# A change to a kernel

A Trainium2 kernel in Tile. Each change is traced through the code before it is run; then its result is given, and at the end why.

## The inputs

From the reference program:

~~~python
D_MODEL = 1024
BATCH = 1
SEQ = 512
DEPTH = 1
N_MEM = 256
GRID_W = 64
HY_W = 512
NA_HEADS = 8
NA_HEAD_DIM = 64
NA_W = NA_HEADS * NA_HEAD_DIM
NA_WIN_ROWS = 8
NA_WIN_COLS = 16
SC_W = 512
XA_HEADS = 4
XA_HEAD_DIM = D_MODEL // XA_HEADS
D_FF = 2816
HY_ORDER = 2
HY_EMB = 33
HY_HIDDEN = 64
HY_FAST_DECAY = 0.3
HY_SLOW_DECAY = 1.5
HY_TARGET = 1e-2
N_BRANCH = 3
EPS = 1e-6
PROJ_W = 3 * HY_W + 3 * NA_W + 3 * SC_W + N_BRANCH * D_MODEL
kernel_name = "hybrid_hyena_natten_shortconv_encoder"
_drawn_inputs = setup_inputs
def setup_inputs(seed: int = 0) -> dict:
    key = jax.random.key(seed)
    ks = jax.random.split(key, 24)
    def nrm(k, shape, scale):
        return jax.random.normal(k, shape, jnp.float32) * scale
    return {
        "x": nrm(ks[0], (BATCH, SEQ, D_MODEL), 1.0),
        "mem": nrm(ks[1], (BATCH, N_MEM, D_MODEL), 1.0),
        "norm_gains": 1.0 + nrm(ks[2], (DEPTH, 6, D_MODEL), 0.05),
        "mem_norm": 1.0 + nrm(ks[3], (DEPTH, D_MODEL), 0.05),
        "w_in": nrm(ks[4], (DEPTH, D_MODEL, PROJ_W), D_MODEL ** -0.5),
        "gate_bias": nrm(ks[5], (DEPTH, N_BRANCH, D_MODEL), 0.02),
        "hy_short_w": nrm(ks[6], (DEPTH, 3, 3 * HY_W), 3 ** -0.5),
        "hy_w1": nrm(ks[7], (DEPTH, HY_EMB, HY_HIDDEN), HY_EMB ** -0.5),
        "hy_b1": nrm(ks[8], (DEPTH, HY_HIDDEN), 0.02),
        "hy_w2": nrm(ks[9], (DEPTH, HY_HIDDEN, HY_HIDDEN), HY_HIDDEN ** -0.5),
        "hy_b2": nrm(ks[10], (DEPTH, HY_HIDDEN), 0.02),
        "hy_w3": nrm(ks[11], (DEPTH, HY_HIDDEN, 2 * HY_ORDER * HY_W), 0.05 * HY_HIDDEN ** -0.5),
        "hy_freq": 1.0 + nrm(ks[12], (DEPTH, 2, HY_HIDDEN), 0.05),
        "hy_bias": nrm(ks[13], (DEPTH, HY_ORDER, HY_W), 0.1),
        "na_rpb": nrm(ks[14], (DEPTH, NA_HEADS, 2 * NA_WIN_ROWS - 1, 2 * NA_WIN_COLS - 1), 0.02),
        "sc_conv_w": nrm(ks[15], (DEPTH, 3, SC_W), 3 ** -0.5),
        "w_branch": nrm(ks[16], (DEPTH, N_BRANCH, HY_W, D_MODEL), HY_W ** -0.5),
        "w_out": nrm(ks[17], (DEPTH, D_MODEL, D_MODEL), D_MODEL ** -0.5),
        "xa_wq": nrm(ks[18], (DEPTH, D_MODEL, D_MODEL), D_MODEL ** -0.5),
        "xa_wkv": nrm(ks[19], (DEPTH, D_MODEL, 2 * D_MODEL), D_MODEL ** -0.5),
        "xa_wo": nrm(ks[20], (DEPTH, D_MODEL, D_MODEL), D_MODEL ** -0.5),
        "ffn_up": nrm(ks[21], (DEPTH, D_MODEL, 2 * D_FF), D_MODEL ** -0.5),
        "ffn_conv": nrm(ks[22], (DEPTH, 3, 2 * D_FF), 3 ** -0.5),
        "ffn_down": nrm(ks[23], (DEPTH, D_FF, D_MODEL), D_FF ** -0.5),
    }
def setup_inputs(seed=0):
    import zlib
    import numpy as np
    out = dict(_drawn_inputs(seed))
    spreads = {}
    factors = {'gate_bias': 8.0, 'hy_b1': 8.0, 'hy_b2': 8.0, 'hy_freq': 8.0, 'na_rpb': 26.761}
    for name, (base, spread) in spreads.items():
        noise = np.random.default_rng([zlib.crc32(name.encode()), seed]).standard_normal(out[name].shape)
        drawn = base * np.exp(spread * noise) if base else spread * noise
        out[name] = __import__('jax').numpy.asarray(drawn.astype(out[name].dtype))
    for name, factor in factors.items():
        out[name] = (out[name] * factor).astype(out[name].dtype)
    return out
~~~

## The kernel

This version passes the check below. Parts that the changes do not touch are left out, as marked.

~~~python
from contextlib import ExitStack
from itertools import islice
import concourse.bass as bass
from concourse import mybir
F32 = mybir.dt.float32
F32R = mybir.dt.float32r
ACT = mybir.ActivationFunctionType
ALU = mybir.AluOpType
AX = mybir.AxisListType
PSUM = bass.MemoryType.PSUM
P = 128
L = 512
D = 1024
M = 256
KD = D // P
CH = 512
FF = 2816
KF = FF // P
EPS = 1e-6
PI = 3.1415925
GM = 0
GB = GM + 8
HYW = GB + 24
SCW = HYW + 36
FFW = SCW + 12
NCOL = FFW + 132
def f(ap):
    return ap.bitcast(F32)
def rev(ap):
    pat = [list(q) for q in ap.ap]
    step, n = pat[-1]
    pat[-1] = [-step, n]
    return bass.AP(ap.tensor, ap.offset + (n - 1) * step, pat)
def shaped(ap, offset, *dims):
    return bass.AP(ap.tensor, ap.offset + offset, [list(ap.ap[0])] + [list(q) for q in dims])
class Trunk:
    def __init__(self, ctx, tc, d, dump=None):
        self.ctx, self.tc, self.nc, self.d = ctx, tc, tc.nc, d
        self.dump = dump or (lambda *a: None)
        self.little = ctx.enter_context(tc.tile_pool(name="little", bufs=1))
        self.base = ctx.enter_context(tc.tile_pool(name="base", bufs=1))
        self.dram = ctx.enter_context(tc.tile_pool(name="scratch", bufs=1, space=bass.MemoryType.DRAM))
        self.psum = ctx.enter_context(tc.tile_pool(name="psum", bufs=1, space=PSUM))
    def pool(self, name, **kw):
        return self.tc.tile_pool(name=name, bufs=1, reuse_waits="tile", **kw)
    def mm_bank(self):
        return self.psum.tile([P, 512], F32, tag="mm", bufs=4, name="mm")
    def aux_bank(self):
        return self.psum.tile([P, 512], F32, tag="aux", bufs=4, name="aux")
    def tmp(self, tag, shape=(P, 512), bufs=2, dtype=F32):
        return self.little.tile(list(shape), dtype, tag=tag, bufs=bufs, name=tag)
    def high(self, out, in_, scale=1.0):
        self.nc.scalar.activation(out=out, in_=in_, func=ACT.Copy, bias=0.0, scale=scale)
    def low(self, out, in_, high, eng=None):
        (eng or self.nc.vector).tensor_tensor(out=out, in0=in_, in1=f(high), op=ALU.subtract)
    def split(self, out_h, out_l, in_, eng=None):
        self.high(out_h, in_)
        self.low(out_l, in_, out_h, eng)
    def mm3(self, out, a, b, first, last):
        (ah, al), (bh, bl) = a, b
        mm = self.nc.tensor.matmul
        mm(out, ah, bh, start=first, stop=False)
        mm(out, ah, bl, start=False, stop=False)
        mm(out, al, bh, start=False, stop=last)
    def block(self, src):
        h = self.base.tile([P, 1024], F32R, tag="wh", bufs=4, name="wh")
        lo = self.base.tile([P, 1024], F32R, tag="wl", bufs=4, name="wl")
        self.load_split(h[:], lo[:], src)
        return h, lo
    def block_parts(self, src):
        raw, h, lo = (self.base.tile([P, 1024], t, tag=tag, bufs=n, name=tag) for tag, t, n in
                      (("wr", F32, 3), ("wh", F32R, 4), ("wl", F32R, 4)))
        for c in self.HALVES:
            self.nc.sync.dma_start(out=raw[:, c], in_=src[:, c])
            self.split(h[:, c], lo[:, c], raw[:, c])
            yield h, lo
    def load_raw(self, src):
        raw = self.base.tile([P, 1024], F32, tag="wr", bufs=3, name="wr")
        self.nc.sync.dma_start(out=raw[:], in_=src)
        return raw
    def load_split(self, h, lo, src, eng=None):
        self.split(h, lo, self.load_raw(src)[:], eng)
    def colvec(self, c):
        return self.cols[:, c : c + 1]
    WARM = 10
    def first_constants(self):
        nc, b = self.nc, self.little
        self.ones = b.tile([P, P], F32, name="ones")
        nc.vector.memset(self.ones[:], 1.0)
        self.high(self.aux_bank()[:, 0:8], self.ones[:, 0:8])
        ps = self.aux_bank()
        for i in range(self.WARM):
            nc.tensor.matmul(ps[:, :P], self.ones[:], self.ones[:], start=i == 0, stop=i == self.WARM - 1)
        self.gain0 = b.tile([P, KD], F32, name="gain0")
        nc.sync.dma_start(out=self.gain0[:], in_=self.d["gain0"])
    def constants(self):
        nc, b, d = self.nc, self.little, self.d
        self.cols = b.tile([P, NCOL], F32, name="cols")
        nc.sync.dma_start(out=self.cols[:], in_=d["cols"])
        self.ident = b.tile([P, P], F32, name="ident")
        nc.sync.dma_start(out=self.ident[:], in_=d["ident"])
        self.eps = b.tile([P, 33], F32, name="eps")
        nc.vector.memset(self.eps[:, 0:1], EPS)
    def rstd(self, ssq, n):
        nc, v = self.nc, self.nc.vector
        m, q, r = (self.tmp("rstd" + s, (P, 4), bufs=2)[:, :n] for s in "mqr")
        v.tensor_scalar(out=m, in0=ssq, scalar1=1.0 / D, scalar2=EPS, op0=ALU.mult, op1=ALU.add)
        nc.scalar.activation(out=q, in_=m, func=ACT.Sqrt)
        v.reciprocal(out=r, in_=q)
        v.tensor_tensor(out=q, in0=r, in1=r, op=ALU.mult)
        v.tensor_tensor(out=q, in0=q, in1=m, op=ALU.mult)
        v.tensor_scalar(out=q, in0=q, scalar1=-0.5, scalar2=1.5, op0=ALU.mult, op1=ALU.add)
        v.tensor_tensor(out=r, in0=r, in1=q, op=ALU.mult)
        return r
    def token_squares(self, tot, n):
        ps = self.aux_bank()
        nt, last = n // P, len(tot) - 1
        for j in range(nt):
            for i, t in enumerate(tot):
                self.nc.tensor.matmul(ps[:, j : j + 1], t[:, j * P : (j + 1) * P], self.ones[:, 0:1],
                                      start=j == i == 0, stop=j == nt - 1 and i == last)
        return ps
    def token_rstd(self, pool, ssq, n):
        nc = self.nc
        nt = n // P
        r = self.rstd(ssq[:, :nt], nt)
        bc = self.aux_bank()
        dg = pool.tile([P, nt, P], F32, name="diag")
        nc.vector.tensor_tensor(out=dg[:], in0=shaped(self.ident[:], 0, [0, nt], [1, P]), in1=shaped(r, 0, [1, nt], [0, P]),
                                op=ALU.mult)
        nc.tensor.matmul(bc[:, :n], self.ones[:], dg[:].rearrange("p a b -> p (a b)"), start=True, stop=True)
        return bc, r
    def load_feature(self, pool, src, n, k):
        raw = pool.tile([P, n], F32, tag="nc_raw", bufs=KD, name="nc_raw")
        self.nc.sync.dma_start(out=raw[:], in_=src[:, k, :])
        return raw
    def squares(self, pool, raw, n, tot, square, add):
        sq = pool.tile([P, n], F32, tag="nc_sq", bufs=4, name="nc_sq")
        if square is self.nc.scalar:
            square.activation(out=sq[:], in_=raw[:], func=ACT.Square)
        else:
            square.tensor_tensor(out=sq[:], in0=raw[:], in1=raw[:], op=ALU.mult)
        if tot is not None:
            add.tensor_tensor(out=sq[:], in0=sq[:], in1=tot[:], op=ALU.add)
        return sq
    def normed(self, pool, keep, raw, bc, n, gcol, name):
        t = pool.tile([P, n], F32, tag="nc_sq", bufs=4, name="nc_t")
        self.nc.vector.scalar_tensor_tensor(out=t[:], in0=raw[:], scalar=self.colvec(gcol), in1=bc, op0=ALU.mult, op1=ALU.mult)
        h = keep.tile([P, n], F32R, tag=name + "h", bufs=KD, name=name + "h")
        lo = keep.tile([P, n], F32R, tag=name + "l", bufs=KD, name=name + "l")
        self.split(h[:], lo[:], t[:])
        return h, lo
    def norm_columns(self, pool, src, n, gcol, name, keep, out):
        raws, tot = [], None
        for k in range(KD):
            raws.append(self.load_feature(pool, src, n, k))
            tot = self.squares(pool, raws[k], n, tot, self.nc.scalar, self.nc.vector)
        yield
        bc, _ = self.token_rstd(pool, self.token_squares([tot[:]], n), n)
        out += zip(*[self.normed(pool, keep, raws[k], bc[:, :n], n, gcol + k, name) for k in range(KD)])
        yield
    def open_input(self, pn, pf, keep, ahead, small):
        nc = self.nc
        eh, el, raws = [], [], []
        def feature():
            k = len(raws)
            raws.append(self.load_feature(pn, self.d["xt"], L, k))
            g = self.gain0[:, k : k + 1]
            h = pf.tile([P, L], F32R, tag="h" + "ab"[k // 4], bufs=4, name="eh")
            lo = pf.tile([P, L], F32R, tag="l" + "ab"[k // 4], bufs=4, name="el")
            self.high(h[:], raws[k][:], g)
            nc.vector.scalar_tensor_tensor(out=lo[:], in0=raws[k][:], scalar=g, in1=f(h[:]), op0=ALU.mult, op1=ALU.subtract)
            eh.append(h)
            el.append(lo)
        banks = [self.mm_bank() for _ in range(4)]
        ws = []
        def part(b, ks):
            h, lo = ws[b]
            for k in ks:
                c = slice(k * P, (k + 1) * P)
                self.mm3(banks[b][:], (h[:, c], lo[:, c]), (eh[k][:], el[k][:]), k == 0, k == KD - 1)
        first = self.block_parts(ahead[0])
        feature()
        ws.append(next(first))
        feature()
        next(first)
        feature()
        ws.append(self.block(ahead[1]))
        feature()
        ws.append(self.block(ahead[2]))
        for k in range(4, KD):
            feature()
        small()
# ... lines 194 to 199 left out
        next(sine)
        for k in range(4, KD):
            for b in range(3):
                part(b, (k,))
        tot = None
        for k in range(KD):
            tot = self.squares(pn, raws[k], L, tot, nc.scalar, nc.vector)
        part(3, range(4))
        ssq = self.token_squares([tot[:]], L)
        part(3, range(4, 6))
        bc, r = self.token_rstd(pn, ssq, L)
        part(3, range(6, KD))
        next(sine)
        scale = pf.tile([P, L], F32, name="scale")
        nc.vector.tensor_copy(out=scale[:], in_=bc[:])
        self.token_scale = pf.tile([P, P], F32, name="token_scale")
        nc.vector.tensor_copy(out=self.token_scale[:, 0:4], in_=r)
        def scaled(b):
            t = self.tap() if b == 3 else pf.tile([P, L], F32, tag="scaled", bufs=3, name="scaled")
            nc.vector.tensor_tensor(out=t[:], in0=banks[b][:], in1=scale[:], op=ALU.mult)
            return t
        def norm(k):
            t = pn.tile([P, L], F32, tag="nc_sq", bufs=4, name="nc_t")
            nc.vector.scalar_tensor_tensor(out=t[:], in0=raws[k][:], scalar=self.gain0[:, k : k + 1], in1=scale[:],
                                           op0=ALU.mult, op1=ALU.mult)
            h = keep.tile([P, L], F32R, tag="xh", bufs=KD, name="xh")
            lo = keep.tile([P, L], F32R, tag="xl", bufs=KD, name="xl")
            self.split(h[:], lo[:], t[:])
            return h, lo
        return (eh, el), scaled, norm, sine
    def tap(self):
        return self.ht.tile([P, L], F32, tag="tap", bufs=1, name="tap")
    def project(self, src, x, n=L):
        h, lo = self.block(src) if isinstance(src, bass.AP) else src
        ps = self.mm_bank()
        for k in range(KD):
            c = slice(k * P, (k + 1) * P)
            self.mm3(ps[:, :n], (h[:, c], lo[:, c]), (x[0][k][:], x[1][k][:]), k == 0, k == KD - 1)
        return ps
    def projections(self, srcs, x):
        srcs = iter(srcs)
        ws = [self.block(src) for src in islice(srcs, 2)]
        yield
        while ws:
            ws += [self.block(src) for src in islice(srcs, 1)]
            yield self.project(ws.pop(0), x)
    def conv3(self, out, ps, col, spare=False):
        nc = self.nc
        w0, w1, w2 = col
        nc.scalar.activation(out=out, in_=ps, func=ACT.Copy, bias=0.0, scale=self.colvec(w1))
        nc.vector.scalar_tensor_tensor(
            out=out[:, 1:L], in0=ps[:, 0 : L - 1], scalar=self.colvec(w0), in1=out[:, 1:L], op0=ALU.mult, op1=ALU.add
        )
        if spare:
            t = self.tap()
            self.high(t[:, 1:L], ps[:, 1:L], self.colvec(w2))
            nc.gpsimd.tensor_tensor(out=out[:, 0 : L - 1], in0=out[:, 0 : L - 1], in1=t[:, 1:L], op=ALU.add)
        else:
            nc.vector.scalar_tensor_tensor(
                out=out[:, 0 : L - 1], in0=ps[:, 1:L], scalar=self.colvec(w2), in1=out[:, 0 : L - 1], op0=ALU.mult, op1=ALU.add
            )
    def sine(self, pool, ps, rows, bcol, fcol):
        nc, v = self.nc, self.nc.vector
        a, t, n = (pool.tile([P, CH], F32, tag=tag, bufs=b, name=tag)[:rows, :] for tag, b in (("hfa", 2), ("hfb", 2), ("dec", 2)))
        sm = self.small
        v.tensor_scalar(out=a, in0=ps, scalar1=sm[:rows, bcol : bcol + 1], scalar2=sm[:rows, fcol : fcol + 1],
                        op0=ALU.add, op1=ALU.mult)
        magic = 12582912.0
        v.tensor_scalar(out=t, in0=a, scalar1=0.15915494309189535, scalar2=magic, op0=ALU.mult, op1=ALU.add)
        v.tensor_scalar(out=n, in0=t, scalar1=-magic, scalar2=None, op0=ALU.add)
        for c in (6.28125, 0.0019353071795864769):
            v.scalar_tensor_tensor(out=a, in0=n, scalar=-c, in1=a, op0=ALU.mult, op1=ALU.add)
        v.tensor_scalar(out=t, in0=a, scalar1=PI, scalar2=-PI, op0=ALU.min, op1=ALU.max)
        nc.scalar.activation(out=n, in_=t, func=ACT.Sin)
        return n
    def filter_small(self, pool):
        d = self.d
        self.small = pool.tile([P, 64], F32, name="hysmall")
        self.z = pool.tile([P, CH], F32, tag="dec", bufs=2, name="z")
        self.w12 = pool.tile([33, 64], F32, name="w1"), pool.tile([64, P], F32, name="w2")
        for out, n in ((self.small[:, 0:4], "small"), (self.w12[0][:], "w1"), (self.w12[1][:], "w2")):
            self.nc.sync.dma_start(out=out, in_=d["hy_" + n])
        self.nc.sync.dma_start(out=self.z[:33, :], in_=d["z"])
    def filter_net(self, pool, keep):
        nc = self.nc
        w1, w2 = self.w12
        ps = self.aux_bank()
        nc.tensor.matmul(ps[:64, :], w1[:], self.z[:33, :], start=True, stop=True)
        h1 = self.sine(pool, ps[:64, :], 64, 0, 1)
        yield
        ps = self.aux_bank()
        nc.tensor.matmul(ps[:], w2[:], h1, start=True, stop=True)
        yield
        h2 = self.sine(pool, ps[:], P, 2, 3)
        hs = keep.tile([P, L], F32, tag="vx2", bufs=4, name="h2s")[:].bitcast(F32R)
        self.high(hs, h2)
        self.low(hs[64:, :], h2[64:, :], hs[64:, :])
        yield hs
    def filter_mats(self, pool):
        nc, d = self.nc, self.d
        mats = {}
        for n in ("cos", "sin"):
            h, lo = (pool.tile([P, 1024], F32R, name=n + s) for s in "hl")
            for c in self.HALVES:
                raw = pool.tile([P, CH], F32, tag="kt", bufs=4, name="raw")
                nc.sync.dma_start(out=raw[:], in_=d["hy_" + n][:, c])
                self.split(h[:, c], lo[:, c], raw[:], nc.gpsimd)
            mats[n] = tuple(q[:].rearrange("p (a b) -> p a b", a=4) for q in (h, lo))
        self.kd = self.dram.tile([2, 2, P, 8, 256], F32, name="kd")
        return mats
    def filter_taps(self, pool, hs, o):
        nc, d = self.nc, self.d
        w3a, w3b = (pool.tile([P, 1024], F32R, tag="w3" + n, bufs=1, name="w3" + n) for n in "ab")
        raw = self.load_raw(d["hy_w3"][o])
        w3 = pool.tile([P, 1024], F32, tag="w3", bufs=1, name="w3")
# ... lines 315 to 318 left out
        bias = self.mats.tile([1, CH], F32, tag="od", bufs=2, name="hybias")
        nc.sync.dma_start(out=bias[:], in_=d["hy_bias"][:, o, :])
        ab = {}
        for t in range(4):
            dec = pool.tile([P, CH], F32, tag="dec", bufs=2, name="dec")
            nc.sync.dma_start(out=dec[:], in_=d["decay"][:, t, :])
            part = []
            for i, n in enumerate("ab"):
# ... lines 327 to 331 left out
                e = pool.tile([P, CH], F32, tag="hf" + n, bufs=2, name="hf")
# ... lines 333 to 338 left out
            for n, s in zip("ab", part):
                h = pool.tile([P, CH], F32R, tag="h" + n, bufs=4, name="h" + n)
                lo = pool.tile([P, CH], F32R, tag="l" + n, bufs=4, name="l" + n)
# ... lines 342 to 344 left out
    PLACES = ((0, 1), (6, 3), (4, 5), (2, 7))
    def spectra(self, pool, mats, ab, o):
        nc = self.nc
        half = slice(0, P), slice(P, 2 * P)
        for ri, (n, m) in enumerate((("a", "cos"), ("b", "sin"))):
            def product(tiles, fs):
                ps = self.aux_bank()
                for t in tiles:
                    self.mm3(ps[:], tuple(q[:, t, fs] for q in mats[m]), ab[n, t], t == tiles[0], t == tiles[-1])
                return ps
            four, two = product((0,), half[0]), product((1,), half[0])
            odd = [product((2, 3), half[ft]) for ft in range(2)]
            plus, minus = (pool.tile([P, CH], F32, tag="od", bufs=2, name="od") for _ in range(2))
# ... lines 358 to 360 left out
            for ft, ev in enumerate((plus, minus)):
                for side in range(2):
                    k = pool.tile([P, CH], F32, tag="kt", bufs=4, name="kt")
# ... lines 364 to 372 left out
    def hyena_consts(self, pool):
        nc, d = self.nc, self.d
        self.waves = {}
        raws = [pool.tile([P, 2048], F32, tag="ab", bufs=2, name="raw") for _ in range(2)]
        for i, n in enumerate(("f", "e", "o")):
            raw = raws[i % 2][:, i // 2 * 1024 : (i // 2 + 1) * 1024]
            nc.sync.dma_start(out=raw, in_=d["hy_" + n])
            h, lo = (pool.tile([P, 1024], F32R, name="wave" + n + q) for q in "hl")
            self.split(h[:], lo[:], raw, nc.gpsimd if i else None)
            self.waves[n] = (h, lo)
    def hyena_project(self, pool, blk, got):
        t = pool.tile([P, L], F32, tag="vx%d" % (blk // 4), bufs=4, name="vx")
        self.conv3(t[:], got[:], [HYW + tap * 12 + blk for tap in range(3)], blk not in (0, 1, 4, 5))
        return t
    def conv_in(self, pool, v):
        nc = self.nc
        sh, sl = (pool.tile([P, 4, 256], F32R, tag="s" + q, bufs=1, name="s" + q) for q in "hl")
        for i in range(2):
            tr = self.aux_bank()
            for r in range(4):
                nc.tensor.transpose(tr[:, r * P : (r + 1) * P], shaped(v[i][:], r, [4, P]), self.ident[:])
            cs = slice(i * P, (i + 1) * P)
            t3 = tr[:].rearrange("p (a b) -> p a b", a=4)
            self.split(sh[:, :, cs], sl[:, :, cs], t3)
        return sh, sl
    def conv_forward(self, pool, c, o, folded):
        nc, v = self.nc, self.nc.vector
        sh, sl = folded
        k = pool.tile([P, 8, 256], F32, tag="kst", bufs=1, name="kst")
        for i in range(2):
            nc.sync.dma_start(out=k[:, 4 * i : 4 * i + 4], in_=self.kd[o, c, :, 4 * i : 4 * i + 4])
        wh, wl = self.waves["f"]
        def sums(r):
            ps = self.aux_bank()
            for cs in range(2):
                w = slice((2 * r + cs) * P, (2 * r + cs + 1) * P)
                self.mm3(ps[:, cs * 256 : (cs + 1) * 256], (wh[:, w], wl[:, w]), (sh[:, r, :], sl[:, r, :]), cs == 0, cs == 1)
            return ps
        even, odd, plus = (pool.tile([P, 1024], F32, tag="fly" + q, bufs=1, name="fly") for q in "eop")
# ... lines 412 to 426 left out
        a, b = (pool.tile([P, 2048], F32, tag="ab", bufs=2, name="ab") for _ in range(2))
# ... lines 428 to 435 left out
            def part(i, step):
                return shaped(t[:], 256 * i, [256 * step, 2], [1, 256])
# ... lines 438 to 442 left out
    def conv_split(self, pool, y):
        out = []
        for t, q in zip(y, "cs"):
            h, lo = (self.products.tile([P, 4, 256], F32R, tag="y" + q + s, bufs=1, name="y" + q + s) for s in "hl")
            self.split(h[:], lo[:], shaped(t[:], 256, [512, 4], [1, 256]))
            out.append((h, lo))
        return out
# ... lines 450 to 462 left out
    def short_conv(self, pool, banks, i, out):
        nc = self.nc
        cg = pool.tile([P, L], F32, tag="scg", bufs=1, name="scg")
        self.high(cg[:], next(banks)[:])
        yield
        cx = pool.tile([P, L], F32, tag="scx", bufs=1, name="scx")
        nc.vector.tensor_tensor(out=cx[:], in0=next(banks)[:], in1=cg[:], op=ALU.mult)
        t = pool.tile([P, L], F32, tag="sct", bufs=1, name="sct")
        self.conv3(t[:], cx[:], [SCW + tap * 4 + i for tap in range(3)])
        yield
        y = pool.tile([P, L], F32, tag="yc", bufs=4, name="yc")
# ... lines 474 to 476 left out
    BASES = (0, 8, 24, 32)
    def values(self, pool, x, ws):
        nc = self.nc
        banks = [self.mm_bank() for _ in range(4)]
# ... lines 481 to 488 left out
        self.vd = self.dram.tile([8, 64, CH], F32, name="vd")
        for j in range(4):
            t = pool.tile([P, CH], F32, tag="scaled", bufs=3, name="vraw")
            self.high(t[:], banks[j][:], self.token_scale[:, j : j + 1])
            nc.sync.dma_start(out=self.vd[2 * j : 2 * j + 2], in_=t[:])
    def value_tiles(self, pool):
        v = {}
        for b in range(4):
            for j in range(2):
                t = pool.tile([P, CH], F32, tag="v", bufs=8, name="v")
                c = self.BASES[b] + 16 * j
                self.nc.sync.dma_start(out=t[:], in_=self.vd[:, c : c + 16, :].rearrange("r c x -> c r x"))
                v[b, j] = t
        return v
    def natten(self, pool, yp, x, between):
        nc, d = self.nc, self.d
        mask = pool.tile([P, 4, 32], F32, name="mask")
        nc.sync.dma_start(out=mask[:, 0:3], in_=d["na_mask"])
        out, heads, weights, turned, v = [], {}, {}, {}, None
        for step in range(19):
# ... lines 509 to 515 left out
            if step >= 3 and step % 2:
# ... lines 517 to 520 left out
                if first % 4:
                    hi, lo = (yp.tile([P, L], F32R, tag="yb" + q, bufs=4, name="yb" + q) for q in "hl")
                    src = shaped(po[:], 7 * 16 + 15, [128, 4], [-16, 8], [-1, 16])
                    nat = [[16, 4], [64, 8], [1, 16]]
                    self.high(shaped(hi[:], 0, *nat), src)
                    self.low(shaped(lo[:], 0, *nat), src, shaped(hi[:], 0, *nat))
                    out.append((hi[:], lo[:]))
# ... lines 528 to 531 left out
    def na_project(self, pool, hp, x):
# ... lines 533 to 536 left out
        for e in range(2):
            own, oth = slice(64 * e, 64 * e + 64), slice(64 - 64 * e, 128 - 64 * e)
            qa = pool.tile([P, L], F32R, tag="qa", bufs=4, name="qa")
            src = shaped(pq[own, :], 7 * 64 + 15, [16, 4], [-64, 8], [-1, 16])
            self.high(qa[own, :].rearrange("p (b r c) -> p b r c", b=4, r=8), src)
            self.low(qa[oth, :].rearrange("p (b r c) -> p b r c", b=4, r=8), src,
                     qa[own, :].rearrange("p (b r c) -> p b r c", b=4, r=8))
            ka = pool.tile([P, L], F32R, tag="ka", bufs=4, name="ka")
            kb = pool.tile([P, L], F32R, tag="kb", bufs=3, name="kb")
            self.high(ka[own, :], pk[own, :])
            self.low(ka[oth, :], pk[own, :], ka[own, :])
            nc.sync.dma_start(out=f(kb[oth, :]), in_=f(ka[own, :]))
# ... lines 549 to 551 left out
    def na_weights(self, pool, h, bp, head, mask):
        nc, d = self.nc, self.d
        qa, ka, kb, gm = head
        if gm is None:
            g = pool.tile([P, 8, 48], F32, tag="rpb", bufs=1, name="rpb")
            src = bass.AP(d["na_rpb"].tensor, d["na_rpb"].offset + h * 16 * 720, [[48, 8], [720, 16], [1, 384]])
            nc.sync.dma_start(out=g[:].rearrange("p r x -> p (r x)"), in_=src)
            gm = head[3] = []
            for i, x0 in enumerate((16, 8, 0)):
                t = pool.tile([P, 8, 32], F32, tag="gm", bufs=4, name="gm")
                nc.gpsimd.tensor_tensor(out=t[:], in0=g[:, :, x0 : x0 + 32], in1=shaped(mask[:], 32 * i, [0, 8], [1, 32]),
                                        op=ALU.add)
                gm.append(t)
        ps = self.aux_bank()
        for i in range(2):
            b = 2 * bp + i
            q = qa[:, b * P : (b + 1) * P]
            o = ps[:, i * 256 : (i + 1) * 256]
            nc.tensor.matmul(o, q, shaped(ka[:], self.BASES[b], [64, 8], [1, 32]), start=i == 0, stop=False)
            nc.tensor.matmul(o, q, shaped(kb[:], self.BASES[b], [64, 8], [1, 32]), start=False, stop=i == 1)
        s = pool.tile([P, 2, 256], F32, tag="nas", bufs=3, name="nas")
        for i in range(2):
            b = 2 * bp + i
            turned = [1, 32], [32, 8]
            nc.vector.scalar_tensor_tensor(
                out=s[:, i, :].rearrange("p (c r) -> p c r", r=8),
                in0=shaped(ps[:], i * 256, *turned), scalar=0.125,
                in1=shaped(gm[(0, 1, 1, 2)[b]][:], 0, *turned), op0=ALU.mult, op1=ALU.add,
            )
        self.softmax(pool, s, s, 1.0)
        return s
    def na_turn(self, pool, s, way):
        nc = self.nc
        tr = self.aux_bank()
        for i in range(4):
            nc.tensor.transpose(tr[:, i * P : (i + 1) * P], s[:, i // 2, (i % 2) * P : (i % 2 + 1) * P], self.ident[:])
        pt = pool.tile([P, 512], F32, tag="npt", bufs=3, name="npt")
        (self.high if way else nc.vector.tensor_copy)(pt[:], tr[:])
        return pt
    def na_values(self, h, bp, pts, v, po):
        for i in range(2):
            b = 2 * bp + i
            for j in range(2):
                for e, pt in enumerate(pts):
                    self.nc.tensor.matmul(
                        po[64 * e : 64 * e + 64, b * P : (b + 1) * P], v[b, j][:, (h + e) * 64 : (h + e + 1) * 64],
                        pt[:, (2 * i + j) * P : (2 * i + j + 1) * P],
                        start=b == 0 and j == 0, stop=b == 3 and j == 1,
                    )
    def softmax(self, pool, out, s, scale):
# ... lines 602 to 613 left out
    def split_tiles(self, pool, name, ys):
        out = []
        for y in ys:
            h, lo = (pool.tile([P, L], F32R, tag=name + q, bufs=4, name=name + q) for q in "hl")
            self.split(h[:], lo[:], y[:])
            out.append((h[:], lo[:]))
        return out
    def gate(self, pool, b, dt, x, tag, bufs):
        g = pool.tile([P, L], F32, tag=tag, bufs=bufs, name=tag)
        ps = self.project(self.d["w_in"][36 + 8 * b + dt], x)
        self.nc.scalar.activation(out=g[:], in_=ps[:], func=ACT.Sigmoid, bias=self.colvec(GB + 8 * b + dt), scale=1.0)
        return g
    def branch(self, w, i, y):
        ps = self.mm_bank()
        for k in range(4):
            c = slice(i * 512 + k * P, i * 512 + (k + 1) * P)
            self.mm3(ps[:], (w[0][:, c], w[1][:, c]), y[k], k == 0, k == 3)
        return ps
    BESIDE = 14
    def merge_first(self, pool, dp, x, ya, yc, out):
# ... lines 634 to 649 left out
        for i in range(2):
            ps = self.branch(w, i, yc)
            nc.vector.tensor_tensor(out=gc[i][:], in0=ps[:], in1=gc[i][:], op=ALU.mult)
            nc.gpsimd.tensor_tensor(out=gs[i][:], in0=gs[i][:], in1=gc[i][:], op=ALU.add)
        yield
        for i in range(2):
            gb.append(self.gate(pool, 1, 2 * dp + i, x, "gmid", 4))
            yield
    def merge_last(self, mp, dp, first, yb):
        nc = self.nc
        gs, gb = first
        out = []
        w = self.block(self.d["w_branch"][dp, 1])
        for i in range(2):
            ps = self.branch(w, i, yb)
            nc.vector.tensor_tensor(out=gb[i][:], in0=ps[:], in1=gb[i][:], op=ALU.mult)
            nc.vector.tensor_tensor(out=gs[i][:], in0=gs[i][:], in1=gb[i][:], op=ALU.add)
            h, lo = (mp.tile([P, L], F32R, tag="m" + q, bufs=KD, name="m" + q) for q in "hl")
            self.split(h[:], lo[:], gs[i][:])
            out.append((h, lo))
        return out
    def token_product(self, wres, src, lhs, gain, gain2, ht, between=()):
        w = {}
        for n in range(2):
# ... lines 674 to 682 left out
        for j in range(4):
            js = slice(j * P, (j + 1) * P)
            banks = []
            for n in range(2):
                ps = self.mm_bank()
                for k in range(KD):
                    c = slice((k % 2) * 512, (k % 2 + 1) * 512)
                    self.mm3(ps[:], tuple(q[:, js] for q in lhs[k]), tuple(q[:, c] for q in w[n, k // 2]), k == 0, k == KD - 1)
                banks.append(ps)
                if not n and j >= 2:
                    self.turn_tile(j - 2, late[j - 2], ht)
            next(between, None)
            late.append(self.norms(j, banks, gain, gain2))
        return [lambda: self.turn_tile(2, late[2], ht), lambda: self.turn_tile(3, late[3], ht)]
    def wide_blocks(self, pool, n):
        return [[pool.tile([P, 1024], F32R, tag="wres" + q, bufs=n, name="wres") for q in "hl"] for _ in range(n)]
    def gain(self, i):
        g = self.res.tile([P, D], F32, tag="gb", bufs=2, name="gb")
        self.nc.sync.dma_start(out=g[:], in_=self.d["gains"][i].partition_broadcast(P))
        return g
    def square_sum(self, acc, in_, junk):
        self.nc.scalar.activation(out=junk, in_=in_, func=ACT.Square, accum_out=acc)
    def rstd_sqrt(self, ssq, rest=None):
        nc, v = self.nc, self.nc.vector
        bias = self.eps[:, 0:1]
        if rest is not None:
            e = self.tmp("rste", (P, 1), bufs=4)
            v.tensor_scalar(out=e[:], in0=rest, scalar1=1.0 / D, scalar2=EPS, op0=ALU.mult, op1=ALU.add)
            bias = e[:]
        q = self.tmp("rstr", (P, 1), bufs=4)
        nc.scalar.activation(out=q[:], in_=ssq, func=ACT.Sqrt, bias=bias, scale=1.0 / D)
        m = self.tmp("rstm", (P, 1), bufs=4)
        v.tensor_scalar(out=m[:], in0=ssq, scalar1=1.0 / D, scalar2=bias, op0=ALU.mult, op1=ALU.add)
        r = self.tmp("rsto", (P, 1), bufs=4)
        v.reciprocal(out=r[:], in_=q[:])
        v.scalar_tensor_tensor(out=q[:], in0=r[:], scalar=r[:, 0:1], in1=m[:], op0=ALU.mult, op1=ALU.mult)
        v.tensor_scalar(out=q[:], in0=q[:], scalar1=-0.5, scalar2=1.5, op0=ALU.mult, op1=ALU.add)
        v.tensor_tensor(out=r[:], in0=r[:], in1=q[:], op=ALU.mult)
        return r
    HALVES = (slice(0, 512), slice(512, 1024))
    def norms(self, j, banks, gain, gain2):
        nc, x = self.nc, self.xr[j]
        acc = self.tmp("ssqp", (P, 2), bufs=4)
        t = self.res.tile([P, D], F32, tag="nt", bufs=2, name="nt")
        for n, c in enumerate(self.HALVES):
            self.square_sum(acc[:, n : n + 1], banks[n][:], t[:, c])
        r = self.rstd_sqrt(acc[:, 1:2], acc[:, 0:1])
        for n, c in enumerate(self.HALVES):
            nc.vector.scalar_tensor_tensor(out=t[:, c], in0=banks[n][:], scalar=r[:, 0:1], in1=gain[:, c],
                                           op0=ALU.mult, op1=ALU.mult)
            nc.vector.tensor_tensor(out=x[:, c], in0=x[:, c], in1=t[:, c], op=ALU.add)
        acc = self.tmp("ssqx", (P, 2), bufs=4)
        for n, c in enumerate(self.HALVES):
            self.square_sum(acc[:, n : n + 1], x[:, c], t[:, c])
        r = self.rstd_sqrt(acc[:, 1:2], acc[:, 0:1])
        for c in self.HALVES:
            nc.vector.scalar_tensor_tensor(out=t[:, c], in0=x[:, c], scalar=r[:, 0:1], in1=gain2[:, c],
                                           op0=ALU.mult, op1=ALU.mult)
        return t
    def turn_tile(self, j, t, ht):
        js = slice((j % 2) * P, (j % 2 + 1) * P)
        h, lo = (t[:, j // 2] for t in ht)
        for q in range(2):
            tr = self.aux_bank()
            for k in range(4):
                c = q * 512 + k * P
                self.nc.tensor.transpose(tr[:, k * P : (k + 1) * P], t[:, c : c + P], self.ident[:])
            t3 = tr[:].rearrange("p (a b) -> p a b", a=4)
            self.split(h[:, 4 * q : 4 * q + 4, js], lo[:, 4 * q : 4 * q + 4, js], t3)
    def halves(self, pool, name):
        return [pool.tile([P, 2, KD, 256], F32R, tag=name + q, bufs=1, name=name + q) for q in "hl"]
    def project_half(self, ps, w, ht, i):
        for k in range(KD):
            c = slice(k * P, (k + 1) * P)
            self.mm3(ps[:, i * 256 : (i + 1) * 256], tuple(q[:, c] for q in w), tuple(q[:, i, k, :] for q in ht),
                     i == 0 and k == 0, i == 1 and k == KD - 1)
    def project_all(self, ps, w, ht):
        for k in range(KD):
            c = slice(k * P, (k + 1) * P)
            self.mm3(ps[:], tuple(q[:, c] for q in w), tuple(q[:, :, k, :] for q in ht), k == 0, k == KD - 1)
    def keys(self, kv, mem, tiles):
        km = []
        for kt in tiles:
            ps = self.project(self.d["xa_wk"][kt], mem, M)
            h, lo = (kv.tile([P, M], F32R, tag="km" + q, bufs=KD, name="km") for q in "hl")
            self.split(h[:], lo[:], ps[:, :M])
            km.append((h[:], lo[:]))
        return km
    def memory_values(self, vm, mem, n):
        banks = [self.mm_bank() for _ in range(2)]
        for kp in range(4):
            h, lo = self.block(self.d["xa_wv"][n, kp])
            for kk in range(2):
                k = 2 * kp + kk
                c = slice(kk * 512, (kk + 1) * 512)
                for j in range(2):
                    js = slice(j * P, (j + 1) * P)
                    self.mm3(banks[j][:], (mem[0][k][:, js], mem[1][k][:, js]), (h[:, c], lo[:, c]), k == 0, k == KD - 1)
        c = slice(n * 512, (n + 1) * 512)
        for j in range(2):
            self.split(vm[j][0][:, c], vm[j][1][:, c], banks[j][:])
    def query(self, pool, ht, kt):
        w = self.block(self.d["xa_wq"][kt])
        ps = self.mm_bank()
        self.project_all(ps, w, ht)
        h, lo = (pool.tile([P, L], F32R, tag="qo" + s, bufs=10, name="xq") for s in "hl")
        self.split(h[:], lo[:], ps[:])
        return h, lo
    def scores(self, pool, h, q, km):
        out = []
        for tp in range(2):
            ps = self.aux_bank()
            for i in range(2):
                js = slice((2 * tp + i) * P, (2 * tp + i + 1) * P)
                for kk in range(2):
                    kt = 2 * h + kk
                    self.mm3(ps[:, i * 256 : (i + 1) * 256], tuple(s[:, js] for s in q[kt]), km[kt],
                             i == 0 and kk == 0, i == 1 and kk == 1)
            s = pool.tile([P, 2, 256], F32, tag="xas", bufs=4, name="xas")
            self.softmax(pool, s, ps[:].rearrange("p (a b) -> p a b", a=2), 0.0625)
            out.append(s)
        return out
    def turn_scores(self, pool, ss):
        pt = []
        for j in range(2):
            tr = self.aux_bank()
            for i in range(4):
                self.nc.tensor.transpose(tr[:, i * P : (i + 1) * P], ss[i // 2][:, i % 2, j * P : (j + 1) * P], self.ident[:])
            hi, lo = (pool.tile([P, L], F32R, tag="pt" + s, bufs=2, name="pt") for s in "hl")
            self.split(hi[:], lo[:], tr[:])
            pt.append((hi[:], lo[:]))
        return pt
    def attended(self, pool, h, pt, vm):
        out = []
        for v in range(2):
            c = slice(h * 256 + v * P, h * 256 + (v + 1) * P)
            ps = self.mm_bank()
            for j in range(2):
                self.mm3(ps[:], tuple(s[:, c] for s in vm[j]), pt[j], j == 0, j == 1)
            hi, lo = (pool.tile([P, L], F32R, tag="qo" + s, bufs=10, name="o") for s in "hl")
            self.split(hi[:], lo[:], ps[:])
            out.append((hi, lo))
        return out
    AHEAD = 4
    def mlp_up(self, tp, ap, ht, last):
        nc, d = self.nc, self.d
        order = [i + KF * s for i in range(KF) for s in range(2)]
        pend = []
        for n, c in enumerate(order[: self.AHEAD]):
            w = self.block(d["ffn_up"][c])
            ps = self.mm_bank()
            self.project_half(ps, w, ht, 0)
            pend.append((w, ps))
            if n == 1:
                last[0]()
        last[1]()
        act = []
        for n, c in enumerate(order):
            if n < self.AHEAD:
                w, ps = pend[n]
                self.project_half(ps, w, ht, 1)
            else:
                w = self.block(d["ffn_up"][c])
                ps = self.mm_bank()
                self.project_all(ps, w, ht)
            val = n % 2
            u = tp.tile([P, L], F32, tag="u%d" % val, bufs=2, name="u")
            self.conv3(u[:], ps[:], [FFW + tap * 44 + c for tap in range(3)])
            if not val:
                nc.scalar.activation(out=u[:], in_=u[:], func=ACT.Gelu_apprx_tanh)
                g = u
            else:
                nc.vector.tensor_tensor(out=u[:], in0=u[:], in1=g[:], op=ALU.mult)
                h, lo = (ap.tile([P, L], F32R, tag="act" + q, bufs=KF, name="act") for q in "hl")
                self.split(h[:], lo[:], u[:])
                act.append((h, lo))
        return act
    LATE = 6
    def mlp_down(self, yp, act):
        nc, d = self.nc, self.d
        gain = self.gain(5)
        acc = [self.tmp("ssqp", (P, 2), bufs=4) for _ in range(4)]
        ys = [[yp.tile([P, 512], F32, tag="y0", bufs=8, name="y0") for _ in range(4)] for _ in range(2)]
        for n in range(2):
            banks = [self.mm_bank() for _ in range(4)]
            ws = []
            def one(j, k):
                c = slice((k % 2) * 512, (k % 2 + 1) * 512)
                js = slice(j * P, (j + 1) * P)
                self.mm3(banks[j][:], tuple(q[:, js] for q in act[k]), tuple(q[:, c] for q in ws[k // 2]), k == 0, k == KF - 1)
            late = self.LATE if n else 0
            for kp in range(KF // 2):
                ws.append(self.block(d["ffn_down"][n, kp]))
                for k in (2 * kp, 2 * kp + 1):
                    if k < KF - late:
                        for j in range(4):
                            one(j, k)
            for j in range(4):
                for k in range(KF - late, KF):
                    one(j, k)
                junk = yp.tile([P, 512], F32, tag="y1", bufs=2, name="y1")
                self.square_sum(acc[j][:, n : n + 1], banks[j][:], junk[:])
                nc.vector.tensor_tensor(out=ys[n][j][:], in0=banks[j][:], in1=gain[:, n * 512 : (n + 1) * 512], op=ALU.mult)
                if not n:
                    continue
                r = self.rstd_sqrt(acc[j][:, 1:2], acc[j][:, 0:1])
                x = self.xr[j]
                rows = slice(j * P, (j + 1) * P)
                for i, c in enumerate(self.HALVES):
                    nc.vector.scalar_tensor_tensor(out=x[:, c], in0=ys[i][j][:], scalar=r[:, 0:1], in1=x[:, c],
                                                   op0=ALU.mult, op1=ALU.add)
                    nc.sync.dma_start(out=d["out"][rows, c], in_=x[:, c])
    def go(self):
        tc, nc, d = self.tc, self.nc, self.d
        right, left = ExitStack(), ExitStack()
        def on_right(name):
            return right.enter_context(self.pool(name, side="right"))
        def on_left(name):
            return left.enter_context(self.pool(name))
        hp = self.ht = on_right("ht")
        hy = self.hy = on_left("hyena")
        w_in = d["w_in"]
        vx = [None] * 12
        early = (0, 1, 4, 5)
        def column(i, ps):
            vx[i] = self.hyena_project(hy, i, ps)
        with self.pool("filters", side="right") as pf:
            with self.pool("norm1") as pn:
# ... lines 911 to 919 left out
                wv.append(self.block(d["w_v"][0, 2]))
                x += [norm(k) for k in range(4, KD)]
                x = tuple(zip(*x))
                next(taps)
                wv.append(self.block(d["w_v"][0, 3]))
            for i, ps in zip(early, got):
                column(i, ps)
            self.values(pf, raw, wv)
            hyena = (8, 9, 2, 3, 6, 7, 10, 11)
            banks = self.projections([w_in[i] for i in hyena + (28, 32, 24, 29, 33, 25, 30, 34, 26, 31, 35, 27)], x)
            blocks = iter(hyena)
            def columns():
                column(next(blocks), next(banks))
            with self.pool("mats") as self.mats:
                next(banks)
                mats = self.filter_mats(self.mats)
                ab = next(taps)
# ... lines 937 to 954 left out
        def beside():
            for i in (10, 11):
                columns()
                yield
            for i in range(4):
                yield from self.short_conv(sc, banks, i, yc)
        fill = beside()
        with self.pool("products") as self.products, self.pool("spectral") as sp:
            self.hyena_consts(sp)
            parts = ((0, 0), (0, 1), (1, 0), (1, 1))
            last = None
            for n, (o, c) in enumerate(parts):
                next(fill)
                y = self.conv_forward(sp, c, o, folded)
                next(fill)
                if last:
                    self.conv_back(*last)
                next(fill)
                if n < 3:
                    o2, c2 = parts[n + 1]
                    folded = self.conv_in(hy, vx[4 * o2 + 2 * c2 : 4 * o2 + 2 * c2 + 2])
                last = self.conv_split(sp, y), vx[4 * o + 4 + 2 * c : 4 * o + 6 + 2 * c]
            next(fill)
            next(fill)
            self.conv_back(*last)
            for _ in fill:
                pass
# ... lines 982 to 986 left out
        with self.pool("natten") as na:
            first = []
            gates = (None for dp in range(4) for _ in self.merge_first(gp, dp, x, ya, yc, first))
            yb = self.natten(na, yp, x, islice(gates, self.BESIDE))
        mp = on_left("merged")
        merged = []
        for n, _ in enumerate(gates, self.BESIDE + 1):
            if n in (16, 24):
                merged += self.merge_last(mp, n // 8 - 2, first[n // 8 - 2], yb)
        for dp in range(2, 4):
            merged += self.merge_last(mp, dp, first[dp], yb)
        wres = self.wide_blocks(on_left("wide0"), 2)
        right.close()
# ... lines 1000 to 1002 left out
        for j in range(4):
            t = self.res.tile([P, D], F32, tag="xr", bufs=4, name="xr")
# ... lines 1005 to 1012 left out
        mn = on_left("memnorm")
        last = self.token_product(wres, d["w_out"], merged, g1, g2, h2,
                                  self.norm_columns(mn, d["memt"], M, GM, "mn", mpool, mem))
        left.close()
        kv_pool = ExitStack()
        kv = kv_pool.enter_context(self.pool("kv"))
        km = self.keys(kv, mem, range(2))
        last[0]()
        km += self.keys(kv, mem, range(2, 6))
        last[1]()
        km += self.keys(kv, mem, range(6, 8))
        vm = [tuple(kv.tile([P, D], F32R, name="vm%d%s" % (j, q)) for q in "hl") for j in range(2)]
# ... lines 1025 to 1043 left out
        with self.pool("wres2") as wres:
            last = self.token_product(self.wide_blocks(wres, 4), d["xa_wo"], o, g3, g4, h3)
        inner.close()
        for j in range(4):
            self.dump("x2%d" % j, self.xr[j])
        ap = on_left("act")
        with self.pool("up") as tp:
            act = self.mlp_up(tp, ap, h3, last)
        h_pool.close()
        with self.pool("down") as yp:
# ... lines 1054 to 1056 left out
def host(a):
# ... lines 1058 to 1061 left out
    def fcols(w):
        k, n = w.shape
        return c(w.reshape(k // P, P, n // P, P).transpose(2, 1, 0, 3).reshape(n // P, P, k))
    def trows(w):
        k, n = w.shape
        return c(w.reshape(k // 256, 2, P, n // 512, 512).transpose(3, 0, 2, 1, 4).reshape(n // 512, k // 256, P, 1024))
    def vec(v):
        return v.reshape(-1, P).T
# ... lines 1070 to 1083 left out
    ins["x"] = c(x)
    ins["xt"] = c(x.T.reshape(KD, P, L).transpose(1, 0, 2))
    ins["memt"] = c(a["mem"][0].T.reshape(KD, P, M).transpose(1, 0, 2))
    g = a["norm_gains"][0]
    ins["gains"] = c(g)
# ... lines 1089 to 1124 left out
    at = np.arange(32)[None, :]
    mask = []
    for b, base in ((0, 0), (1, 8), (3, 32)):
        first = np.clip(16 * b + back - 8, 0, 48) - base
        mask.append(np.where((at >= first) & (at < first + 16), 0.0, -1e30).astype(f32))
    ins["na_mask"] = c(np.tile(np.stack(mask, axis=1), (8, 1, 1)))
    ins["ident"] = np.eye(P, dtype=f32)
    return ins
def kernel(**inputs):
# ... lines 1134 to 1139 left out
    d = {n: nc.dram_tensor("in_" + n, v.shape, F32, kind="ExternalInput").ap() for n, v in arrays.items()}
    d["out"] = nc.dram_tensor("out", (L, D), F32, kind="ExternalOutput").ap()
# ... lines 1142 to 1146 left out
~~~

## The check

Each version is built for the chip and then run in the instruction-level simulator with its race detector on. The run must end, and the outputs must be finite and agree with the reference within bounds. A version can fail by a data race, a semaphore race, a deadlock, NaN or inf, wrong values, a read of memory that it has not written, or a refusal by the build. The simulator fills memory that was never written with NaN and refuses most reads of bytes that still belong to an earlier tile. Tile gives a tile its slot at its first write; tiles of one tag take their slots in the order in which the code first writes them, while other ready work may be reordered; a deadlock over slots is found when the kernel is built.

## Change 1, to the kernel above

~~~diff
--- before.py
+++ after.py
@@ -58,10 +58,10 @@
         self.low(out_l, in_, out_h, eng)
     def mm3(self, out, a, b, first, last):
         (ah, al), (bh, bl) = a, b
-        mm = self.nc.tensor.matmul
-        mm(out, ah, bh, start=first, stop=False)
-        mm(out, ah, bl, start=False, stop=False)
-        mm(out, al, bh, start=False, stop=last)
+        terms = (ah, bh), (ah, bl), (al, bh)
+        for i, (a, b) in enumerate(terms):
+            for c in (slice(0, 64), slice(64, P)):
+                self.nc.tensor.matmul(out, a[c], b[c], start=first and not i and not c.start, stop=last and i == 2 and c.start == 64)
     def block(self, src):
         h = self.base.tile([P, 1024], F32R, tag="wh", bufs=4, name="wh")
         lo = self.base.tile([P, 1024], F32R, tag="wl", bufs=4, name="wl")
~~~

### Trace

1. The diff has one hunk, the body of `mm3`. It replaces three matmuls of full contraction depth by six. Each of the terms `(ah, bh)`, `(ah, bl)`, `(al, bh)` is issued twice, once on `slice(0, 64)` and once on `slice(64, P)` of dim 0 of both operands. All six write the same `out`. `start` and `stop` are recomputed. No pool tag, tile, slot or DMA changes.

2. Flags, by hand, for `first=True, last=False`. At i=0, c=(0,64): `first and not i and not c.start` is `True and True and True`, so start is set. At i=0, c=(64,128): `not c.start` is False. At i=1 and i=2, `not i` is False. One start per group, as before. Stop with `last=True`: only i=2, c.start=64, the sixth and last. For a middle k both stay off. In `sums`, `cs == 0` starts the bank once and `cs == 1` stops it, also as before. The flags close correctly.

3. Is the sum the same? Contracting rows 0-63 and then rows 64-127 adds to the full 128-row product if each pair lands in order. The tuple `terms` is built before the loop rebinds `a, b`, so rebinding does not damage the terms. `bh` and `bl` keep their meaning. Only fp32 summation order changes. The arithmetic closes.

4. Operand shapes. In `project`, `h[:, c]` is [128,128] and `x[0][k][:]` is [128,512]; `a[c]` gives [64,128] and `b[c]` gives [64,512]. In `sums`, `sh[:, r, :]` is [128,256], halved to [64,256]. In `project_all`, `q[:, :, k, :]` is [128,2,256], halved to [64,2,256]. Both operands of each matmul start at the same partition, 0 or 64. The Trainium skill's tensor-engine page allows row positions at 0/32/64/96, so 64 is legal. The bytes read are the bytes read before. Callers inside `conv_back` and other omitted parts cannot be checked for a shallower operand.

5. Does the output range or column tile change? `out` still has the stationary operand's column count as partitions, 128 in the printed calls, and at most 512 fp32 in one bank. It does not.

6. Where do the two halves run in the array? The row position follows the operands' start partition. A depth of 64 from partition 0 occupies rows 0-63; a depth of 64 from partition 64 occupies rows 64-127. These are two disjoint row tiles. The old matmuls filled all 128 rows, so consecutive ones shared every row group and streamed one behind another. The new neighbours share none, and the tensor-engine page describes matmuls in distinct row groups as running concurrently, with starts about 4 ns apart.

7. Question: may both write `out` at the same time? In the first trip of `project`, matmul 1 (rows 0-63, start) and matmul 2 (rows 64-127) both target `ps[:, :512]`, the whole of one `mm` bank, partitions 0-127. Matmul 3 returns to rows 0-63 with the same bank, matmul 4 to rows 64-127, and so on through k=7. Every adjacent pair alternates row tiles onto the same bank and the same four quadrants.

8. What orders them? Both sit on the TensorE queue, so in-order issue is present. The skill's PSUM page states that different row tiles may not access one PSUM bank at the same time and that software must synchronise them; its measurement is a collision error, or silently wrong sums for very narrow outputs. Queue order is therefore not the missing synchronisation. The diff adds no wait, and no engine instruction stands between the two matmuls inside the inner loop.

9. Could Tile supply the wait? Its bank tracking serialises two engines on a bank, but gives two TensorE instructions queue order only, and that is named as insufficient across row tiles. Nothing printed adds a manual dependency. Suspicion confirmed: an unordered same-bank write pair.

10. Remaining places. `na_values` and the fp32 `token_squares` do not use `mm3`. Its `po[64 * e : 64 * e + 64, ...]` writes come from column tiles on disjoint partitions, a different case that is permitted. Readers of `ps` still depend on all six matmuls, so evacuation adds no new hazard. Slots are untouched, so no new deadlock arises.

11. Weighing: flags, bytes and arithmetic hold; the fault is two row tiles accumulating into one bank with no synchronisation. It is met at the first `part(0, ...)` in `open_input` or at any earlier `mm3`, and repeats in every product. The forecast is a PSUM bank conflict reported as a data race; the residual doubt is whether the detector treats queue order as sufficient.

Verdict before the run: it fails with a data race (chance of passing: 17 in 100).

### Result

The version failed with a data race.

~~~text
PsumBankConflict: PSUM bank conflict (core 0): PE WRITE(mm_95) and the earlier PE WRITE(mm_95) both use PSUM bank 4, partitions 0-31, and nothing orders them: the earlier instruction is PE instruction #11 and engine PE is only synchronized with PE instructions through #0. PSUM collision: two Tensor Engine matmuls from different row tiles (stationary operands at SBUF partitions 0 and 64, tiling mode 64x128) write the same PSUM bank quadrant (partitions 0-127 and 0-127) without ordering. The PE array runs different row tiles of one tiling mode concurrently; on trn2 this is NRT error 1004 (PSUM_COLLISION) at 4 or more fp32 columns per matmul and silently wrong sums at 1-2 columns.
Prior Instruction I-188 :  PE Matmult wait:S[Activation_49]>=4 out=[dt.float32@mm_95_set:[[512, 128], [1, 512]]] in=[dt.float32r@eh_101_set:[[512, 64], [1, 512]], dt.float32r@wh_106_set:[[1024, 64], [1, 128]]] start_tensor_calc=True stop_tensor_calc=False tile_size=(64, 128) tile_position=(0, 0) 
Current Instruction I-189 :  PE Matmult out=[dt.float32@mm_95_set:[[512, 128], [1, 512]]] in=[dt.float32r@eh_101_set+32768:[[512, 64], [1, 512]], dt.float32r@wh_106_set+65536:[[1024, 64], [1, 128]]] start_tensor_calc=False stop_tensor_calc=False tile_size=(64, 128) tile_position=(64, 0) 
~~~

## Why change 1 failed

Another version passed the same check. Against the failing version:

~~~diff
--- before.py
+++ after.py
@@ -58,10 +58,10 @@
         self.low(out_l, in_, out_h, eng)
     def mm3(self, out, a, b, first, last):
         (ah, al), (bh, bl) = a, b
-        terms = (ah, bh), (ah, bl), (al, bh)
-        for i, (a, b) in enumerate(terms):
-            for c in (slice(0, 64), slice(64, P)):
-                self.nc.tensor.matmul(out, a[c], b[c], start=first and not i and not c.start, stop=last and i == 2 and c.start == 64)
+        mm = self.nc.tensor.matmul
+        mm(out, ah, bh, start=first, stop=False)
+        mm(out, ah, bl, start=False, stop=False)
+        mm(out, al, bh, start=False, stop=last)
     def block(self, src):
         h = self.base.tile([P, 1024], F32R, tag="wh", bufs=4, name="wh")
         lo = self.base.tile([P, 1024], F32R, tag="wl", bufs=4, name="wl")
@@ -760,6 +760,14 @@
         for k in range(KD):
             c = slice(k * P, (k + 1) * P)
             self.mm3(ps[:], tuple(q[:, c] for q in w), tuple(q[:, :, k, :] for q in ht), k == 0, k == KD - 1)
+    def project_rows(self, banks, w, ht):
+        mm = self.nc.tensor.matmul
+        for k in range(KD):
+            c = slice(k * P, (k + 1) * P)
+            (wh, wl), (xh, xl) = (q[:, c] for q in w), (q[:, :, k, :] for q in ht)
+            for i, (a, b) in enumerate(((wh, xh), (wh, xl), (wl, xh))):
+                for ps, r in zip(banks, (slice(0, 64), slice(64, P))):
+                    mm(ps[:], a[r], b[r], start=k == i == 0, stop=k == KD - 1 and i == 2)
     def keys(self, kv, mem, tiles):
         km = []
         for kt in tiles:
@@ -843,10 +851,14 @@
                 self.project_half(ps, w, ht, 1)
             else:
                 w = self.block(d["ffn_up"][c])
-                ps = self.mm_bank()
-                self.project_all(ps, w, ht)
+                banks = self.mm_bank(), self.aux_bank()
+                self.project_rows(banks, w, ht)
+                ps, other = banks
             val = n % 2
             u = tp.tile([P, L], F32, tag="u%d" % val, bufs=2, name="u")
+            if n >= self.AHEAD:
+                self.high(u[:], other[:])
+                nc.vector.tensor_tensor(out=ps[:], in0=ps[:], in1=u[:], op=ALU.add)
             self.conv3(u[:], ps[:], [FFW + tap * 44 + c for tap in range(3)])
             if not val:
                 nc.scalar.activation(out=u[:], in_=u[:], func=ACT.Gelu_apprx_tanh)
~~~

The new inner loop in `mm3`, `for c in (slice(0, 64), slice(64, P)):`, issues `matmul(out, a[c], b[c], ...)` twice into the same `out`. Operands starting at partition 0 use tile position (0, 0), those at 64 use (64, 0), so the two halves are different row tiles of mode 64x128. I-188 (`start_tensor_calc=True`) and I-189 (False) read `eh_101`/`wh_106` rows 0-63 and 64-127 and both write `mm_95`, bank 4, partitions 0-127, 512 columns. I-189 carries no wait, and queue order does not keep row tiles apart.

The deciding rule is in the message and on the skill's PSUM page: different row tiles may not access one bank at the same time, and software must order them. The unchanged `mm3` was protected because each matmul covered all 128 rows, so neighbours shared every row group.

The passing version cures it: hunk 1 restores the full-depth matmuls, while hunks 2 and 3 keep row splitting in `project_rows` but give rows 0-63 an `mm_bank` and rows 64-127 an `aux_bank`, and add the two afterwards. On trn2 the same fault is expected to raise an error: the skill page measured `PSUM_COLLISION`, error 1004, at four or more fp32 columns; this version's 512 columns were not run on one.

The trace in hindsight. The forecast was right, and by the right cause. Steps 6 to 9 decided it: disjoint rows, one bank, and queue order named as insufficient across row tiles. One overstatement, step 11: "repeats in every product"; products in `na_values`, `na_weights`, `token_squares` and `filter_net` call `matmul` directly, so only `mm3` products carry the fault. Step 11's first meeting place, `part(0, ...)`, fits the message: `eh`, `wh`, `start_tensor_calc=True`. Its doubt whether the detector accepts queue order is settled: it does not. Step 4 left operands in unprinted callers unchecked; the verdict did not need them.

To carry over. When a change splits a matmul's contraction across partition ranges, check that each row tile of one tiling mode accumulates into its own PSUM bank, or that a wait or an explicit drain orders them, since TensorE queue order does not separate such row tiles in one bank quadrant.
